# A change to a kernel

A Trainium2 kernel in raw Bass for eight cores. Each change is traced through the code before it is run; then its result is given, and at the end why.

## The inputs

From the reference program:

~~~python
D_MODEL = 1024
BATCH = 8
SEQ = 4096
DEPTH = 1
DEC_BATCH = 128
DEC_SEQ = 1
PAST_LEN = 16384
N_META = 16
MIX_WIDTH = D_MODEL
ATTN_WIDTH = MIX_WIDTH // 2
POOL_WIDTH = MIX_WIDTH - ATTN_WIDTH
HEAD_DIM = 64
N_HEADS = ATTN_WIDTH // HEAD_DIM
N_KV_HEADS = max(1, N_HEADS // 4)
GQA_GROUP = N_HEADS // N_KV_HEADS
WINDOW = 128
BLOCK = 128
SM_SCALE = HEAD_DIM ** -0.5
POOL_WINDOWS = (2, 4, 8, 16)
N_POOL_GROUPS = len(POOL_WINDOWS)
POOL_GROUP_WIDTH = POOL_WIDTH // N_POOL_GROUPS
POOL_STATE = max(POOL_WINDOWS) - 1
D_FF = ((8 * D_MODEL // 3 + 127) // 128) * 128
CONV_WIDTH = 3
CONV_STATE = CONV_WIDTH - 1
QKV_WIDTH = (N_HEADS + 2 * N_KV_HEADS) * HEAD_DIM
IN_WIDTH = QKV_WIDTH + POOL_WIDTH
RMS_EPS = 1e-6
F32 = jnp.float32
def setup_inputs(seed: int = 0) -> dict:
    key = jax.random.key(seed)
    ks = jax.random.split(key, 24)
    def nrm(k, shape, scale):
        return jax.random.normal(k, shape, F32) * scale
    def gain(k, shape):
        return 1.0 + nrm(k, shape, 0.05)
    return {
        'x_prompt': nrm(ks[0], (BATCH, SEQ, D_MODEL), 1.0),
        'x_sample': nrm(ks[1], (DEC_BATCH, DEC_SEQ, D_MODEL), 1.0),
        'cache_k': nrm(ks[2], (DEPTH, DEC_BATCH, WINDOW, N_KV_HEADS, HEAD_DIM), 1.0),
        'cache_v': nrm(ks[3], (DEPTH, DEC_BATCH, WINDOW, N_KV_HEADS, HEAD_DIM), 1.0),
        'state_pool': nrm(ks[4], (DEPTH, DEC_BATCH, POOL_STATE, POOL_WIDTH), 1.0),
        'state_conv': nrm(ks[5], (DEPTH, DEC_BATCH, CONV_STATE, 2 * D_FF), 1.0),
        'meta': nrm(ks[6], (N_META, D_MODEL), 1.0),
        'w_in': nrm(ks[7], (DEPTH, D_MODEL, IN_WIDTH), D_MODEL ** -0.5),
        'b_in': nrm(ks[8], (DEPTH, IN_WIDTH), 0.02),
        'sinks': nrm(ks[9], (DEPTH, N_HEADS), 1.0),
        'w_pool': nrm(ks[10], (DEPTH, N_POOL_GROUPS, POOL_GROUP_WIDTH, POOL_GROUP_WIDTH), POOL_GROUP_WIDTH ** -0.5),
        'pool_scale': 1.0 + nrm(ks[11], (DEPTH, POOL_WIDTH), 0.1),
        'g_attn_out': gain(ks[12], (DEPTH, ATTN_WIDTH)),
        'g_pool_out': gain(ks[13], (DEPTH, POOL_WIDTH)),
        'w_o': nrm(ks[14], (DEPTH, MIX_WIDTH, D_MODEL), MIX_WIDTH ** -0.5),
        'g_pre_mix': gain(ks[15], (DEPTH, D_MODEL)),
        'g_post_mix': gain(ks[16], (DEPTH, D_MODEL)),
        'g_pre_ffn': gain(ks[17], (DEPTH, D_MODEL)),
        'g_post_ffn': gain(ks[18], (DEPTH, D_MODEL)),
        'w_up': nrm(ks[19], (DEPTH, D_MODEL, 2 * D_FF), D_MODEL ** -0.5),
        'conv_w': nrm(ks[20], (DEPTH, CONV_WIDTH, 2 * D_FF), CONV_WIDTH ** -0.5),
        'conv_b': nrm(ks[21], (DEPTH, 2 * D_FF), 0.02),
        'w_down': nrm(ks[22], (DEPTH, D_FF, D_MODEL), D_FF ** -0.5),
    }
~~~

## The kernel

This version passes the check below. Parts that the changes do not touch are left out, as marked.

~~~python
import contextlib
import numpy as np
import concourse.bass as bass
import concourse.mybir as mybir
from concourse.bass_utils import run_bass_kernel_spmd
F32 = mybir.dt.float32
BF16 = mybir.dt.bfloat16
AF = mybir.ActivationFunctionType
ALU = mybir.AluOpType
AX = mybir.AxisListType
D = 1024
NIN = 1280
DFF = 2816
# ... lines 14 to 25 left out
class Banks:
    def __init__(self):
        self.freed_by = {}
    def claim(self, bank, sem, value):
        before = self.freed_by.get(bank)
        self.freed_by[bank] = (sem, value)
        return before
def build_program():
# ... lines 34 to 78 left out
    with contextlib.ExitStack() as top:
        t = Names()
        s = Names()
        def sb(stack, name, shape, dtype):
            return stack.enter_context(nc.sbuf_tensor(name, list(shape), dtype))
        def ring(stack, name, shape, dtype, n):
            return [sb(stack, "%s%d" % (name, i), shape, dtype) for i in range(n)]
        def sem(name):
            return top.enter_context(nc.semaphore(name))
        t.ps = top.enter_context(nc.psum_tensor("ps", [128, 8, 512], F32))
# ... lines 89 to 92 left out
        t.stat = ring(top, "stat", [128, 8], F32, 8)
        W_up01 = sb(top, "W_up01", [128, 24576], BF16)
        W_in = sb(top, "W_in", [128, 8 * NIN], BF16)
        t.W_up = [W_up01[:, 0:12288].rearrange("p (c h n) -> p c h n", c=8, h=2),
                  W_up01[:, 12288:24576].rearrange("p (c h n) -> p c h n", c=8, h=2),
                  W_in[:].rearrange("p (c h n) -> p c h n", c=8, h=2)]
        t.W_in = W_in[:].rearrange("p (c n) -> p c n", c=8)
        xT1 = sb(top, "xT1", [128, 8, 512], BF16)
        t.x1nT = xT1
        t.z = ring(top, "z", [128, D], F32, 2)
        t.ytmp = t.z
        b0 = sb(top, "block0", [128, 1024], F32)
        t.g_pre_ffn_bc = b0
        t.q0T = b0[:, 0:256].bitcast(BF16).rearrange("p (i n) -> p i n", i=4)
        t.dd0 = b0[:, 256:512].bitcast(BF16).rearrange("p (g n) -> p g n", g=4)
        t.U0 = b0[:, 512:640].rearrange("p (g n) -> p g n", g=4)
        t.A0 = b0[:, 640:768].rearrange("p (g n) -> p g n", g=4)
        t.sel = b0[:, 768:896].rearrange("p (r g b) -> p r g b", r=2, g=4)
        t.q0z = b0[:, 896:1024].rearrange("p (h b) -> p h b", h=8)
        early = W_up01[:].bitcast(F32)
        t.stage = [early[:, i * 1280:(i + 1) * 1280] for i in range(4)]
        t.Kc = early[:, 5120:7168].rearrange("p (b c) -> p b c", b=NS)
        t.Vc = early[:, 7168:9216].rearrange("p (b c) -> p b c", b=NS)
        t.KT = early[:, 9216:11264]
        t.spl = early[:, 11264:12288].rearrange("p (r c) -> p r c", r=2)
        s.bar = sem("bar")
        s.dve = sem("dve_step")
        s.pl = sem("pool_step")
        s.out = sem("d_out")
        s.out_p = sem("d_out_pool")
        s.a_xb = sem("a_xb")
        s.a_xT = sem("a_xT")
        s.a_tr = sem("a_tr")
# ... lines 126 to 131 stand in the diff
        s.probs = sem("probs")
        s.qk = sem("qk")
        s.pt0_sb = sem("pt0_sb")
        s.pt1_sb = sem("pt1_sb")
        s.pt_tr = sem("pt_tr")
        s.attn = sem("attn")
        s.pv = sem("pv")
        s.dd0 = sem("dd0")
        s.dd = sem("dd")
        s.wpool = sem("wpool")
        s.mix_p = sem("mix_p")
        s.pool_mm = sem("pool_mm")
        s.mix_a = sem("mix_a")
        s.mixT = sem("mixT")
        s.g_tr = sem("g_tr")
        s.wo_ready = sem("wo_ready")
        s.z = sem("z")
        s.wo_mm = sem("wo_mm")
        s.d_kc = sem("d_kc")
        s.kt_sb = sem("kt_sb")
        s.kt_tr = sem("kt_tr")
        s.q0z = sem("q0z")
        s.qk0 = sem("qk0")
        s.s_sb = sem("s_sb")
        s.s_mm = sem("s_mm")
        s.s_all = sem("s_all")
        s.d_spl = sem("d_spl")
        s.s_norm = sem("s_norm")
        s.s_pt = sem("s_pt")
        s.d_vc = sem("d_vc")
        s.s_ot = sem("s_ot")
        s.s_out = sem("s_out")
# ... lines 164 to 244 left out
        with contextlib.ExitStack() as s1:
# ... lines 246 to 253 left out
            t.b_v = sb(s1, "b_v", [128, 128], F32)
            t.b_k = sb(s1, "b_k", [128, 128], F32)
            t.g_post_mix_bc = sb(s1, "g_post_mix_bc", [128, D], F32)
            t.B = sb(s1, "B", [128, 8, 256], BF16)
            t.cinv = sb(s1, "cinv", [128, 4, 16], F32)
            t.ssq = ring(s1, "ssq", [128, 4], F32, 6)
            t.x = ring(s1, "x", [128, D], F32, 4)
            t.xb = ring(s1, "xb", [128, D], BF16, 2)
            t.xT = [sb(s1, "xT0", [128, 8, 512], BF16), xT1]
            t.qT = ring(s1, "qT", [128, 4, 512], BF16, 2)
            t.kT = ring(s1, "kT", [128, 640], BF16, 2)
            t.uT = sb(s1, "uT", [128, 4, HAL + 512], F32)
            t.win = ring(s1, "win", [128, HAL + 512], F32, 3)
            t.win_tmp = sb(s1, "win_tmp", [128, HAL + 512], F32)
            t.dd = ring(s1, "dd", [128, 4, 512], BF16, 2)
            t.v = ring(s1, "v", [128, 128], BF16, 12)
            t.kv_out = sb(s1, "kv_out", [128, 256], F32)
            t.mx = ring(s1, "mx", [128, 8], F32, 2)
            t.nm = ring(s1, "nm", [128, 8], F32, 2)
            t.den = ring(s1, "den", [128, 8], F32, 2)
            t.sd = ring(s1, "sd", [128, 8], F32, 2)
            t.es = ring(s1, "es", [128, 8], F32, 2)
            t.rd = ring(s1, "rd", [128, 8], F32, 2)
            t.P = ring(s1, "P", [128, 4, 256], BF16, 2)
            t.PT = ring(s1, "PT", [128, 8, 128], BF16, 2)
            t.attn = ring(s1, "attn_sb", [128, 512], F32, 2)
            t.mix_in = ring(s1, "mix_in", [128, D], BF16, 2)
# ... lines 281 to 312 left out
            st.ring = {}
# ... lines 314 to 323 left out
        with contextlib.ExitStack() as s2:
# ... lines 325 to 329 left out
            t.ssq2 = ring(s2, "ssq_f", [128, 4], F32, 8)
# ... lines 331 to 345 left out
            ffn_dve(nc.vector, t, s, st)
            ffn_pool(nc.gpsimd, d, t, s, st)
            ffn_sp(nc.sync, d, t, s, st)
            nc.sync.wait_ge(s.out, 16 * st.out)
            nc.gpsimd.wait_ge(s.out_p, 16 * st.out_p)
    return nc
def stage_end(nc, s, st, n):
    nc.sync.wait_ge(s.out, 16 * st.out)
    nc.sync.wait_ge(s.out_p, 16 * st.out_p)
    nc.tensor.drain().then_inc(s.bar, 1)
    nc.scalar.drain().then_inc(s.bar, 1)
    nc.vector.drain().then_inc(s.bar, 1)
    nc.sync.drain().then_inc(s.bar, 1)
    nc.scalar.wait_ge(s.bar, 4 * n)
    nc.vector.wait_ge(s.bar, 4 * n)
    nc.gpsimd.wait_ge(s.bar, 4 * n)
    nc.sync.wait_ge(s.bar, 4 * n)
def bank(t, i):
    return t.ps[:, i, :]
def bank_bf(t, i):
    return t.ps[:, i, :].bitcast(BF16).rearrange("p (c t) -> p c t", c=8)
def mean_sq(e, t, s, st, out, in_, n, done):
    e.tensor_scalar(out=out, in0=in_, scalar1=1.0 / n, scalar2=EPS, op0=ALU.mult, op1=ALU.add).then_inc(done, 1)
ORD = list(range(1, 13)) + [0] + list(range(13, 33))
POS = {B: p for p, B in enumerate(ORD)}
NSLOT = len(ORD)
FIRST_CHUNKS = ("k", "q0", "q1", "q2", "q3", "u3", "u2", "u1", "u0")
CHUNKS = ("k", "q0", "q1", "u3", "u2", "u1", "u0", "q2", "q3")
PARTS = ((("k",), ("q0",), ("q1",)), (("u3",), ("u2",), ("u1",)), (("u0",), ("v1",), ("q2",)), (("q3",), ("v2", "v3"), ("v4",)))
GROUP_ORDER = (3, 2, 1, 0)
TRB, PTB, PVB = 0, 5, 6
PTBS = (PTB, TRB)
# ... lines 378 to 388 stand in the diff
    B = ORD[p]
    if B == 0 or super_of(B) == 8:
        return None, None
    return super_of(B) + 1, (B - 1) % 4
def norm_of_slot(p):
    B = ORD[p]
    return B + 8 if 0 < B <= 28 else None
def norm_after_slot(p):
    for n in range(p + 1, NSLOT):
        if norm_of_slot(n) is not None:
            return norm_of_slot(n) if norm_of_slot(p) is not None or p < 0 else None
    return None
def heads(half, j):
    return (4 * j + 2 * half, 4 * j + 2 * half + 1)
def ring_bank(st, key, sem, value):
    return take_bank(st, key, RING[len(st.ring) % 3], sem, value)
def take_bank(st, key, bk, sem, value):
    st.ring[key] = bk
    return bk, st.banks.claim(bk, sem, value)
def parts_of(p):
    sn, bi = next_super(p)
    return (sn, ((), (), ())) if sn is None else (sn, PARTS[bi])
def mix_pe(pe, t, s, st):
    claim = st.banks.claim
    def wait_bank(before):
        if before:
            pe.wait_ge(before[0], before[1])
    def a_tr(a):
        pe.wait_ge(s.a_xb, a + 1)
        wait_bank(claim(TRB, s.a_xT, a + 1))
        for c in range(8):
            ins = pe.transpose(out=bank_bf(t, TRB)[:, c, :], in_=t.xb[a % 2][:, c * 128:(c + 1) * 128], identity=t.ident_b[:])
        ins.then_inc(s.a_tr, 1)
    def project(sn, name, bk=None):
        c0 = {"k": 512}.get(name) if name == "k" else 128 * int(name[1]) + (768 if name[0] == "u" else 0)
        n = chunk_no(sn, name)
        pe.wait_ge(s.a_xT, 4 * sn + 1)
        bk, before = ring_bank(st, (sn, name), s.g_ev, n + 1) if bk is None else take_bank(st, (sn, name), bk, s.g_ev, n + 1)
        wait_bank(before)
        for c in range(8):
            ins = pe.matmul(out=bank(t, bk), lhsT=t.W_in[:, c, c0:c0 + 128], rhs=t.xT[sn % 2][:, c, :], start=(c == 0), stop=(c == 7))
        ins.then_inc(s.g_mm, 1)
    def values(B, bk=None):
        sn, bi = super_of(B), (B - 1) % 4
        pe.wait_ge(s.a_xT, B + 1)
        if bi == 2 and B > 4:
# ... lines 435 to 441 stand in the diff
        for c in range(8):
            ins = pe.matmul(out=bank(t, bk)[:, v0:v0 + c1 - c0], lhsT=t.xT[sn % 2][:, c, bi * 128:(bi + 1) * 128], rhs=t.W_in[:, c, c0:c1],
                            start=(c == 0), stop=(c == 7))
        ins.then_inc(s.v_mm, 1)
    def qk(p, half):
        B = ORD[p]
        if B > 0:
            sn, bi = super_of(B), (B - 1) % 4
            pe.wait_ge(s.g_ev, chunk_no(sn, ("q1", "q3")[half]) + 1)
            pe.wait_ge(s.k_halo, sn)
        if p == 0:
            pe.wait_ge(s.d_bias, 16)
        k0 = 240 if B == 0 else 0
        for g in range(2):
            wait_bank(claim(QKB[g], s.probs, 8 * p + 4 * half + 2 * g + 2))
            h = heads(half, g)[0]
            pe.matmul(out=bank(t, QKB[g]).rearrange("p (i k) -> p i k", i=2)[:, :, k0:256], lhsT=t.ident_b[:],
                      rhs=t.B[:, h:h + 2, k0:256], start=True, stop=False)
        for i in range(2):
            for g in range(2):
                gs = slice(64 * g, 64 * g + 64)
                ch = 2 * half + i
                if B == 0:
                    ins = pe.matmul(out=bank(t, QKB[g])[:, i * 256 + 240:i * 256 + 256], lhsT=t.q0T[gs, ch, :], rhs=t.k0m[gs, :],
                                    start=False, stop=(i == 1))
                else:
                    ins = pe.matmul(out=bank(t, QKB[g])[:, i * 256:(i + 1) * 256], lhsT=t.qT[sn % 2][gs, ch, bi * 128:(bi + 1) * 128],
                                    rhs=t.kT[sn % 2][gs, bi * 128:bi * 128 + 256], start=False, stop=(i == 1))
        ins.then_inc(s.qk, 1)
    def pt(p, half):
        pe.wait_ge(s.probs, 8 * p + 4 * half + 4)
        wait_bank(claim(PTBS[half], s.pt0_sb if half == 0 else s.pt1_sb, p + 1))
# ... lines 474 to 477 left out
    def pv(p):
        B = ORD[p]
        if B > 0:
            pe.wait_ge(s.v_sb, B)
        pe.wait_ge(s.pt0_sb, p + 1)
        pe.wait_ge(s.pt1_sb, p + 1)
        wait_bank(claim(PVB, s.attn, p + 1))
        for half in range(2):
            for n in range(4):
                h = heads(half, n // 2)[n % 2]
                for kb in (1,) if B == 0 else (0, 1):
                    v = t.v0 if B == 0 or B + kb == 1 else t.v[(B - 1 + kb) % 12]
                    ins = pe.matmul(out=bank(t, PVB)[:, h * 64:(h + 1) * 64], lhsT=t.PT[half][:, 2 * n + kb, :],
                                    rhs=v[:, (h // 4) * 64:(h // 4 + 1) * 64], start=(kb == 0 or B == 0), stop=(kb == 1))
        ins.then_inc(s.pv, 1)
    def pool_mm(p):
        B = ORD[p]
        if B == 0:
            pe.wait_ge(s.dd0, 5)
            dd = t.dd0
        else:
            pe.wait_ge(s.dd, 4 * super_of(B))
            dd = t.dd[super_of(B) % 2][:, :, ((B - 1) % 4) * 128:((B - 1) % 4 + 1) * 128]
        if p == 0:
            pe.wait_ge(s.wpool, 1)
        wait_bank(claim(PVB, s.mix_p, p + 1))
        for g in range(4):
            ins = pe.matmul(out=bank(t, PVB)[:, g * 128:(g + 1) * 128], lhsT=dd[:, g, :], rhs=t.W_pool[:, g, :], start=True, stop=True)
        ins.then_inc(s.pool_mm, 1)
    def e_tr(p):
        pe.wait_ge(s.mix_a, p + 1)
        pe.wait_ge(s.mix_p, p + 1)
        wait_bank(claim(PVB, s.mixT, p + 1))
        for c in range(8):
            ins = pe.transpose(out=bank_bf(t, PVB)[:, c, :], in_=t.mix_in[p % 2][:, c * 128:(c + 1) * 128], identity=t.ident_b[:])
        ins.then_inc(s.g_tr, 1)
    def wo(p, half):
        if half == 0:
# ... lines 516 to 522 stand in the diff
                            start=(c == 0), stop=(c == 7))
        ins.then_inc(s.wo_mm, 1)
    def sample(p):
        k = p - 1
        if 0 <= k < 4:
            pe.wait_ge(s.d_kc, 16)
            wait_bank(claim(TRB, s.kt_sb, k + 1))
            for i in range(4):
                ins = pe.transpose(out=bank(t, TRB)[:, i * 128:(i + 1) * 128], in_=t.Kc[:, 4 * k + i, :], identity=t.ident_f[:])
            ins.then_inc(s.kt_tr, 1)
        elif k == 4:
            pe.wait_ge(s.kt_sb, 4)
            pe.wait_ge(s.q0z, 8)
            pe.wait_ge(s.qk0, 1)
            wait_bank(claim(TRB, s.s_sb, 2))
            for b in range(NS):
                pe.matmul(out=bank(t, TRB)[:, 0:128].rearrange("p (h b) -> p h b", b=NS)[:, :, b], lhsT=t.KT[:, b * 128:(b + 1) * 128],
                          rhs=t.q0z[:, :, b], start=True, stop=True)
            pe.matmul(out=bank(t, TRB)[:, 128:129], lhsT=t.qk0[:], rhs=t.ones[:], start=True, stop=True).then_inc(s.s_mm, 1)
        elif k == 5:
            pe.wait_ge(s.s_sb, 2)
            wait_bank(claim(TRB, s.s_all, 1))
            pe.transpose(out=bank(t, TRB)[:, 0:128], in_=t.St[:], identity=t.ident_f[:]).then_inc(s.s_mm, 1)
        elif k == 6:
            pe.wait_ge(s.d_spl, 48)
            wait_bank(claim(TRB, s.dd0, 5))
            for g in range(4):
                for r in range(2):
                    ins = pe.matmul(out=bank(t, TRB)[:, g * NS:(g + 1) * NS], lhsT=t.spl[0:120, r, g * 128:(g + 1) * 128],
                                    rhs=t.sel[0:120, r, g, :], start=(r == 0), stop=(r == 1))
            ins.then_inc(s.s_mm, 1)
        elif k == 7:
# ... lines 555 to 581 left out
    claim(PTB, s.cw_sb, 1)
    for i in range(4):
        ins = pe.transpose(out=bank(t, PTB)[:, i * 44:(i + 1) * 44], in_=t.cw_in[0:44, i, :], identity=t.ident_f[0:44, 0:44])
# ... lines 585 to 598 left out
    for i, c0 in enumerate((512, 0, 128, 256)):
        for c in range(8):
            ins = pe.matmul(out=bank(t, 4)[:, i * 128:(i + 1) * 128], lhsT=t.W_in[:, c, c0:c0 + 128], rhs=x0[:, c, :],
# ... lines 602 to 608 left out
    claim(PTB, s.z0, 1)
    for c in range(8):
        ins = pe.matmul(out=bank(t, PTB)[:, 0:256], lhsT=x0[:, c, :], rhs=t.W_in[:, c, 512:768], start=(c == 0), stop=(c == 7))
# ... lines 612 to 629 left out
    for B in range(1, 5):
# ... lines 631 to 633 left out
    for p in range(NSLOT):
        sn, parts = parts_of(p)
        def part(i):
            for x in parts[i]:
                if x[0] == "v":
                    values(4 * (sn - 1) + int(x[1]), PARTB[i])
                else:
                    project(sn, x, PARTB[i])
        pt(p, 0)
        part(0)
        pt(p, 1)
        if p > 0:
            wo(p - 1, 0)
        pv(p)
        sample(p)
        if p + 1 < NSLOT:
            qk(p + 1, 1)
        pool_mm(p)
        if p > 0:
            wo(p - 1, 1)
        part(1)
        if norm_of_slot(p) is not None:
            a_tr(norm_of_slot(p))
        part(2)
        if p + 2 < NSLOT:
            qk(p + 2, 0)
        e_tr(p)
    wo(NSLOT - 1, 0)
    wo(NSLOT - 1, 1)
def mix_act(act, d, t, s, st):
# ... lines 664 to 668 left out
    def evacuate(sn, name):
        n = chunk_no(sn, name)
        ps = bank(t, st.ring[(sn, name)])
# ... lines 672 to 681 left out
        act.activation(out=out, in_=ps, func=AF.Identity, bias=bias, scale=scale).then_inc(s.g_ev, 1)
    def exps(p, half, js):
        B = ORD[p]
# ... lines 685 to 712 left out
    def f_sq_pool(p):
        act.wait_ge(s.pool_mm, p + 1)
        act.activation(out=t.mix_in[p % 2][:, 512:1024], in_=bank(t, PVB), func=AF.Square,
                       accum_out=t.ssq[2 + p % 2][:, 1:2]).then_inc(s.f_sq, 1)
    def mix_in_pool(p):
        act.wait_ge(s.f_rstd, p + 1)
        act.activation(out=t.mix_in[p % 2][:, 512:1024], in_=bank(t, PVB), func=AF.Copy,
                       scale=t.stat[2 + p % 2][:, 3:4]).then_inc(s.mix_p, 1)
    def g_sq(p, half):
# ... lines 722 to 727 left out
        act.activation(out=t.z[p % 2][:, half * 512:(half + 1) * 512], in_=bank(t, st.ring[("wo", p, half)]), func=AF.Square,
# ... lines 729 to 752 left out
    for g in range(4):
        ps = bank(t, 3)[:, g * 128:(g + 1) * 128]
        act.activation(out=t.U0[:, g, 16:32], in_=ps[:, 112:128], func=AF.Identity, bias=t.fm[:, 6 + g:7 + g], scale=1.0).then_inc(s.u0, 1)
        act.activation(out=t.us0[:, g, :], in_=ps[:, 0:16], func=AF.Identity, bias=t.fm[:, 6 + g:7 + g], scale=1.0).then_inc(s.u0, 1)
    act.wait_ge(s.z_mm, 2)
    act.wait_ge(s.q0_zero, 1)
    ps = bank(t, 4)[:, 0:128]
    act.activation(out=t.kT[1][:, 0:128], in_=ps, func=AF.Identity, bias=t.fm[:, 4:5], scale=1.0).then_inc(s.k_halo, 1)
    act.activation(out=t.k0m[:], in_=ps[:, 112:128], func=AF.Identity, bias=t.fm[:, 4:5], scale=1.0)
    act.activation(out=t.k0f[:], in_=ps[:, 0:16], func=AF.Identity, bias=t.fm[:, 4:5], scale=1.0).then_inc(s.k0f, 1)
    for i in range(4):
        ps = bank(t, 6)[:, 0:128] if i == 3 else bank(t, 4)[:, 128 * (i + 1):128 * (i + 2)]
        if i == 3:
            act.wait_ge(s.z_mm, 3)
        act.activation(out=t.q0T[:, i, :], in_=ps, func=AF.Identity, bias=t.fmq[:, i:i + 1], scale=0.125)
        for g in range(2):
            gs = slice(64 * g, 64 * g + 64)
            act.activation(out=t.q0z[gs, 4 * g + i, :], in_=ps[gs, 0:16], func=AF.Identity, bias=t.fm[gs, i:i + 1],
# ... lines 771 to 786 left out
    for p in range(NSLOT):
        sn, parts = parts_of(p)
        def part(i):
            for x in parts[i]:
                if x[0] != "v":
                    evacuate(sn, x)
        if p + 1 < NSLOT:
            exps(p + 1, 0, (0,))
        pt_evac(p)
        if p + 1 < NSLOT:
            exps(p + 1, 0, (1,))
        part(0)
        if p > 0:
            g_sq(p - 1, 0)
        if norm_after_slot(p) is not None:
# ... lines 802 to 805 left out
        if p + 1 < NSLOT:
# ... lines 807 to 809 left out
        part(1)
        mix_in_pool(p)
        part(2)
        if p + 1 < NSLOT:
            sink_exp(p + 1)
    g_sq(NSLOT - 1, 0)
    g_sq(NSLOT - 1, 1)
def mix_dve(dve, t, s, st):
    def step(ins):
        st.dve += 1
        ins.then_inc(s.dve, 1)
        dve.wait_ge(s.dve, st.dve)
    def a_mean(a):
        dve.wait_ge(s.a_sq, a + 1)
        mean_sq(dve, t, s, st, t.stat[a % 2][:, 0:1], t.ssq[a % 2][:, 0:1], D, s.a_ms)
    def a_scale(a):
        dve.wait_ge(s.a_rstd, a + 1)
        if a > 32:
            dve.wait_ge(s.d_gpre, 16)
            dve.scalar_tensor_tensor(out=t.xb[a % 2][:], in0=t.x[a % 4][:], scalar=t.stat[a % 2][:, 1:2], in1=t.g_pre_ffn_bc[:],
                                     op0=ALU.mult, op1=ALU.mult).then_inc(s.a_xb, 1)
            return
        dve.tensor_scalar(out=t.xb[a % 2][:], in0=t.x[a % 4][:], scalar1=t.stat[a % 2][:, 1:2], scalar2=None,
                          op0=ALU.mult).then_inc(s.a_xb, 1)
    def a_evac(a):
        dve.wait_ge(s.a_tr, a + 1)
        if a == 0:
            out = t.x0T[:]
        else:
            sn, bi = super_of(a), (a - 1) % 4
            if sn > 2:
                dve.wait_ge(s.v_mm, 4 * (sn - 2))
            out = t.xT[sn % 2][:, :, bi * 128:(bi + 1) * 128]
        dve.tensor_copy(out=out, in_=bank_bf(t, TRB)).then_inc(s.a_xT, 1)
    def v_evac(B):
        dve.wait_ge(s.v_mm, B + 1 if B > 4 and (B - 1) % 4 == 1 else B)
# ... lines 846 to 857 stand in the diff
        h = heads(half, j)[0]
        dve.wait_ge(s.qk, 2 * p + half + 1)
        if p >= 2 and half == 0 and j == 0:
            dve.wait_ge(s.sd, p - 1)
            dve.wait_ge(s.probs, 8 * (p - 1))
        step(dve.tensor_reduce(out=t.mx[p % 2][:, h:h + 2], in_=bank(t, QKB[j]).rearrange("p (i k) -> p i k", i=2)[:, :, k0:256],
                               axis=AX.X, op=ALU.max))
        dve.tensor_scalar(out=t.nm[p % 2][:, h:h + 1], in0=t.mx[p % 2][:, h:h + 1], scalar1=-1.0, scalar2=t.nsink[:, h:h + 1],
                          op0=ALU.mult, op1=ALU.min)
        dve.tensor_scalar(out=t.nm[p % 2][:, h + 1:h + 2], in0=t.mx[p % 2][:, h + 1:h + 2], scalar1=-1.0, scalar2=t.nsink[:, h + 1:h + 2],
                          op0=ALU.mult, op1=ALU.min).then_inc(s.scores, 1)
    def recip(p):
        dve.wait_ge(s.den, p + 1)
        dve.reciprocal(out=t.rd[p % 2][:], in_=t.den[p % 2][:]).then_inc(s.rd, 1)
    def pt_evac(p):
        dve.wait_ge(s.pt_tr, 2 * p + 1)
        if p > 0:
            dve.wait_ge(s.pv, p)
        dve.tensor_copy(out=t.PT[0][:], in_=bank_bf(t, PTB)).then_inc(s.pt0_sb, 1)
    def attn(p):
        dve.wait_ge(s.pv, p + 1)
        dve.wait_ge(s.rd, p + 1)
        if p >= 2:
            dve.wait_ge(s.mix_a, p - 1)
        dve.tensor_tensor(out=t.attn[p % 2][:].rearrange("p (h e) -> p h e", h=8),
                          in0=bank(t, PVB).rearrange("p (h e) -> p h e", h=8),
                          in1=t.rd[p % 2][:].unsqueeze(2).to_broadcast([128, 8, 64]), op=ALU.mult).then_inc(s.attn, 1)
        if ORD[p] == 0:
            dve.wait_ge(s.d_attns, 128)
            dve.wait_ge(s.attn, p + 1)
            dve.tensor_copy(out=t.attn[p % 2][0:NS, :], in_=t.attn0[0:NS, :]).then_inc(s.attn_s, 1)
    def diff(sn, idx):
        w = 4 * (sn - 1) + idx
        g = GROUP_ORDER[idx]
        dve.wait_ge(s.win_sum, w + 1)
        if idx == 0 and sn > 2:
            dve.wait_ge(s.pool_mm, POS[4 * (sn - 2)] + 1)
        dve.scalar_tensor_tensor(out=t.dd[sn % 2][:, g, :], in0=t.win[w % 3][:, HAL:HAL + 512], scalar=1.0 / POOL_W[g],
                                 in1=t.uT[:, g, HAL:HAL + 512], op0=ALU.mult, op1=ALU.subtract).then_inc(s.dd, 1)
# ... lines 897 to 903 left out
    def mixT(p):
# ... lines 905 to 907 left out
        dve.tensor_copy(out=t.mixT[:], in_=bank_bf(t, PVB)).then_inc(s.mixT, 1)
    def g_mean(p):
        q = t.ssq[4 + p % 2]
        dve.wait_ge(s.g_sq, 2 * p + 2)
        step(dve.tensor_tensor(out=q[:, 2:3], in0=q[:, 0:1], in1=q[:, 1:2], op=ALU.add))
        mean_sq(dve, t, s, st, t.stat[4 + p % 2][:, 0:1], q[:, 2:3], D, s.g_ms)
    def z_out(p):
        dve.wait_ge(s.g_rstd, p + 1)
        if p == 0:
            dve.wait_ge(s.d_gpm, 16)
        for half in range(2):
            dve.scalar_tensor_tensor(out=t.z[p % 2][:, half * 512:(half + 1) * 512], in0=bank(t, st.ring[("wo", p, half)]),
                                     scalar=t.stat[4 + p % 2][:, 1:2], in1=t.g_post_mix_bc[:, half * 512:(half + 1) * 512],
                                     op0=ALU.mult, op1=ALU.mult).then_inc(s.z, 1)
    def sample(p):
        k = p - 1
        if k == 0:
            dve.wait_ge(s.dd0_zero, 1)
            for g in range(4):
                dve.wait_ge(s.sum0, (1, 2, 3, 4)[g])
                src = (t.A0, t.B0, t.C0, t.E0)[g]
                step(dve.tensor_tensor(out=t.d0[:], in0=src[:, 16:32] if g == 3 else src[:, 0, 16:32], in1=t.cinv[:, g, :], op=ALU.mult))
# ... lines 930 to 941 left out
        elif k == 5:
# ... lines 943 to 945 left out
            dve.scalar_tensor_tensor(out=t.Sall[:, 0:128], in0=bank(t, TRB)[:, 0:128], scalar=0.125, in1=t.sbias[:, 0:128], op0=ALU.mult,
                                     op1=ALU.add).then_inc(s.s_all, 1)
            step(dve.scalar_tensor_tensor(out=t.Sall[:, 128:129], in0=t.sm[:, 7:8], scalar=0.125, in1=t.sbias[:, 128:129], op0=ALU.mult,
                                          op1=ALU.add))
            step(dve.tensor_reduce(out=t.sm[:, 0:1], in_=t.Sall[:], axis=AX.X, op=ALU.max))
            step(dve.tensor_tensor(out=t.sm[:, 1:2], in0=t.sm[:, 0:1], in1=t.sink_hb[:], op=ALU.max))
            dve.tensor_scalar(out=t.sm[:, 2:3], in0=t.sm[:, 1:2], scalar1=-1.0, scalar2=None, op0=ALU.mult).then_inc(s.s_max, 1)
        elif k == 6:
            dve.wait_ge(s.s_mm, 3)
            step(dve.tensor_tensor(out=t.ws0[:].rearrange("p g b -> p (g b)"), in0=bank(t, TRB)[:, 0:64],
                                   in1=t.us0[:].rearrange("p g b -> p (g b)"), op=ALU.add))
# ... lines 957 to 962 left out
            step(dve.tensor_tensor(out=t.sm[:, 5:6], in0=t.sm[:, 3:4], in1=t.sm[:, 4:5], op=ALU.add))
            step(dve.reciprocal(out=t.sm[:, 6:7], in_=t.sm[:, 5:6]))
            dve.tensor_scalar(out=t.Pm[:], in0=t.Pm[:], scalar1=t.sm[:, 6:7], scalar2=None, op0=ALU.mult).then_inc(s.s_norm, 1)
        elif k == 9:
# ... lines 967 to 969 left out
            for g in range(2):
                gs = slice(64 * g, 64 * g + 64)
                dve.scalar_tensor_tensor(out=t.o_hb[gs, :], in0=t.vn_hb[gs, :], scalar=t.Pm[gs, 128:129], in1=bank(t, TRB)[gs, 64 * g:64 * g + 64],
                                         op0=ALU.mult, op1=ALU.add).then_inc(s.s_out, 1)
# ... lines 974 to 1017 left out
    dve.tensor_copy(out=t.cwb[:].rearrange("p c i -> p i c"), in_=bank(t, PTB)[:, 0:176].rearrange("p (i c) -> p i c", i=4)).then_inc(s.cw_sb, 1)
    step(dve.tensor_reduce(out=t.meta_rows[:], in_=t.ident_f[:, 112:128], axis=AX.X, op=ALU.add))
# ... lines 1020 to 1027 left out
    dve.tensor_tensor(out=t.z0[:, 0:256], in0=bank(t, PTB)[:, 0:256], in1=t.b_kvu[:, 0:256], op=ALU.add).then_inc(s.z0, 1)
    a_scale(4)
    dve.wait_ge(s.z_mm, 5)
    dve.tensor_tensor(out=t.z0[:, 256:768], in0=bank(t, 7), in1=t.b_kvu[:, 256:768], op=ALU.add).then_inc(s.z0, 1)
# ... lines 1032 to 1034 left out
    step(dve.tensor_copy(out=t.b_k[:], in_=t.b_kvu[:, 0:128]))
    dve.wait_ge(s.d_const, 80)
    dve.tensor_scalar(out=t.nsink[:], in0=t.sink_bc[:], scalar1=-1.0, scalar2=None, op0=ALU.mult).then_inc(s.fm, 1)
    dve.tensor_tensor(out=t.W_pool[:].rearrange("p g e -> p (g e)"), in0=t.wp_in[:], in1=t.ps_bc[:], op=ALU.mult).then_inc(s.wpool, 1)
    dve.wait_ge(s.wpool, 1)
    dve.wait_ge(s.fm, 3)
    for a in range(5, 9):
        a_mean(a)
        scale_wo(2 * a - 10)
        a_scale(a)
        scale_wo(2 * a - 9)
        if a == 8:
            for B in range(1, 5):
                v_evac(B)
        a_evac(a)
        if a < 7:
            for j in range(2):
                score(0, a - 5, j)
    a_mean(9)
    diff(1, 0)
    for p in range(NSLOT):
        sn, parts = parts_of(p)
        B = ORD[p]
        bi = (B - 1) % 4 if B > 0 else None
        def part(i):
            for x in parts[i]:
                if x[0] == "v":
                    v_evac(4 * (sn - 1) + int(x[1]))
        if p + 1 < NSLOT:
            score(p + 1, 0, 0)
        pt_evac(p)
        if p > 0:
# ... lines 1067 to 1072 stand in the diff
        if p == 0:
# ... lines 1074 to 1082 stand in the diff
        f_mean(p)
        if sn is not None and bi == 2:
            diff(sn, 0)
        if sn is not None and bi == 3:
            diff(sn, 1)
        mix_in_attn(p)
        part(1)
        if p > 0:
# ... lines 1091 to 1105 stand in the diff
    return 16 * sum(2 if ORD[x] == 0 else 1 for x in range(p % 2, p + 1, 2))
def mix_pool(pool, d, t, s, st):
    def step(ins):
        st.pl += 1
        ins.then_inc(s.pl, 1)
        pool.wait_ge(s.pl, st.pl)
    def power(out, in_, n, done):
        m = t.mhalf[:] if n == 1 else t.mhalf[:].to_broadcast([128, n])
        pool.tensor_tensor(out=out, in0=in_, in1=m, op=ALU.pow).then_inc(done, 1)
    def a_pow(a):
        pool.wait_ge(s.a_ms, a + 1)
        power(t.stat[a % 2][:, 1:2], t.stat[a % 2][:, 0:1], 1, s.a_rstd)
    def f_pow(p):
        pool.wait_ge(s.f_ms, p + 1)
        power(t.stat[2 + p % 2][:, 2:4], t.stat[2 + p % 2][:, 0:2], 2, s.f_rstd)
    def g_pow(p):
        pool.wait_ge(s.g_ms, p + 1)
        power(t.stat[4 + p % 2][:, 1:2], t.stat[4 + p % 2][:, 0:1], 1, s.g_rstd)
    def sink_diff(p):
        pool.wait_ge(s.scores, 4 * p + 4)
        if p >= 2:
            pool.wait_ge(s.es, p - 1)
        pool.tensor_tensor(out=t.sd[p % 2][:], in0=t.nm[p % 2][:], in1=t.nsink[:], op=ALU.subtract).then_inc(s.sd, 1)
    def den_sum(p):
        pool.wait_ge(s.probs, 8 * p + 8)
        pool.wait_ge(s.es, p + 1)
        pool.tensor_tensor(out=t.den[p % 2][:], in0=t.den[p % 2][:], in1=t.es[p % 2][:], op=ALU.add).then_inc(s.den, 1)
    def store(p):
        B = ORD[p]
        z = t.z[p % 2]
        pool.wait_ge(s.z, 2 * p + 2)
        if B == 0:
            pool.wait_ge(s.d_fillb, 32)
            pool.dma_start(out=d.x1[0:NS, :], in_=z[0:NS, :], accum_op=ALU.add).then_inc(s.d_z[p % 2], 16)
            pool.dma_start(out=d.x1[112:128, :], in_=z[112:128, :], accum_op=ALU.add).then_inc(s.d_z[p % 2], 16)
        else:
            sn = super_of(B)
            pool.wait_ge(s.d_fill[sn % 2], 16 * ((sn + 1) // 2))
            pool.dma_start(out=d.y_prompt[(B - 1) * 128:B * 128, :], in_=z[:], accum_op=ALU.add).then_inc(s.d_z[p % 2], 16)
    def sums(sn, idx):
# ... lines 1146 to 1153 left out
        for k in range(g + 1):
            dst = R if (g - k) % 2 == 0 else X
            lo, sh = (1, 3, 7, 15)[k], 1 << k
            ins = pool.tensor_tensor(out=dst[:, lo:528], in0=src[:, lo:528], in1=src[:, lo - sh:528 - sh], op=ALU.add)
# ... lines 1158 to 1160 left out
            else:
                step(ins)
# ... lines 1163 to 1170 left out
    def block0_sums():
        pool.tensor_tensor(out=t.A0[:, :, 1:32], in0=t.U0[:, :, 1:32], in1=t.U0[:, :, 0:31], op=ALU.add).then_inc(s.sum0, 1)
        pool.wait_ge(s.sum0, 1)
        pool.tensor_tensor(out=t.B0[:, :, 3:32], in0=t.A0[:, 1:4, 3:32], in1=t.A0[:, 1:4, 1:30], op=ALU.add).then_inc(s.sum0, 1)
        pool.wait_ge(s.sum0, 2)
        pool.tensor_tensor(out=t.C0[:, :, 7:32], in0=t.B0[:, 1:3, 7:32], in1=t.B0[:, 1:3, 3:28], op=ALU.add).then_inc(s.sum0, 1)
        pool.wait_ge(s.sum0, 3)
        pool.tensor_tensor(out=t.E0[:, 15:32], in0=t.C0[:, 1, 15:32], in1=t.C0[:, 1, 7:24], op=ALU.add).then_inc(s.sum0, 1)
    def load_up_part(q, r):
        j0, j1 = WUP_GROUPS[q]
        hv, c = r // 4, 2 * (r % 4)
        c0, c1 = hv * DFF + j0 * 128, hv * DFF + j1 * 128
        pool.dma_start(out=t.W_up[q][:, c:c + 2, hv, :],
                       in_=d.w_up[c * 128:(c + 2) * 128, c0:c1].rearrange("(c p) n -> p c n", p=128)).then_inc(s.d_wup[q], 16)
# ... lines 1185 to 1210 left out
    for p in range(NSLOT):
        sn, bi = next_super(p)
        B = ORD[p]
# ... lines 1214 to 1217 left out
        f_pow(p)
        if p + 1 < NSLOT:
            sink_diff(p + 1)
        if p > 0:
            g_pow(p - 1)
        if norm_after_slot(p) is not None:
            a_pow(norm_after_slot(p))
        if p > 0:
            store(p - 1)
        if p + 1 < NSLOT:
            den_sum(p + 1)
        if p == 0:
            pool.dma_start(out=t.Vc[:], in_=d.cv.rearrange("b k c -> k b c")).then_inc(s.d_vc, 16)
        if sn is not None:
            if bi == 0:
                halos(sn)
            elif bi == 1:
                sums(sn, 0)
            elif bi == 2:
                sums(sn, 1)
                sums(sn, 2)
            else:
                sums(sn, 3)
        if 13 <= p < 29:
            if p == 13:
                pool.wait_ge(s.attn_s, 1)
            load_up_part((p - 13) // 8, (p - 13) % 8)
        elif p >= 29:
            if p == 29:
                pool.wait_ge(s.v_mm, 32)
            load_up_part(2, 2 * (p - 29))
            load_up_part(2, 2 * (p - 29) + 1)
# ... lines 1250 to 1256 stand in the diff
    last = NSLOT - 1
    g_pow(last)
    store(last)
def mix_sp(sp, d, t, s, st):
    def load_x(a):
        if a >= 4:
            sp.wait_ge(s.a_xb, a - 3)
        sp.dma_start(out=t.x[a % 4][:], in_=d.xp[(a - 1) * 128:a * 128, :]).then_inc(s.d_x[a % 4], 16)
    def load_win(c):
        if c >= 4:
            sp.wait_ge(s.win, 2 * (c - 3))
        sp.dma_start(out=t.stage[c % 4][:], in_=d.w_in[c * 128:(c + 1) * 128, :]).then_inc(s.d_win[c % 4], 16)
    def load_wo(c):
        sp.wait_ge(s.win, 2 * (c + 5)) if c < 4 else sp.wait_ge(s.wo_ready, c - 3)
        sp.dma_start(out=t.stage[c % 4][:, 0:1024], in_=d.w_o[c * 128:(c + 1) * 128, :]).then_inc(s.d_wo[c % 4], 16)
    def prefill(sn):
        if sn > 2:
            sp.wait_ge(s.d_fill[sn % 2], 16 * ((sn - 1) // 2))
        sp.dma_start(out=d.y_prompt[(sn - 1) * 512:sn * 512, :], in_=d.xp[(sn - 1) * 512:sn * 512, :]).then_inc(s.d_fill[sn % 2], 16)
    load_win(0)
    load_win(1)
    sp.dma_start(out=t.ident_f[:], in_=d.c_ident).then_inc(s.d_ident, 16)
    sp.dma_start(out=t.rows[0:4, 0:64], in_=d.b_in[:, 0:256].rearrange("o (i e) -> (o i) e", i=4)).then_inc(s.d_rows, 16)
    sp.dma_start(out=t.rows[0:4, 64:128], in_=d.b_in[:, 256:512].rearrange("o (i e) -> (o i) e", i=4)).then_inc(s.d_rows, 16)
    sp.dma_start(out=t.rows[4:10, :], in_=d.b_in[:, 512:1280].rearrange("o (i e) -> (o i) e", i=6)).then_inc(s.d_rows, 16)
    sp.dma_start(out=t.rows[10:18, :], in_=d.g_pre_mix.rearrange("o (i e) -> (o i) e", i=8)).then_inc(s.d_rows, 16)
    sp.dma_start(out=t.rows[18:22, :], in_=d.g_attn.rearrange("o (i e) -> (o i) e", i=4)).then_inc(s.d_rows, 16)
    sp.dma_start(out=t.rows[22:26, :], in_=d.g_pool.rearrange("o (i e) -> (o i) e", i=4)).then_inc(s.d_rows, 16)
    sp.wait_ge(s.x_zero, 1)
    sp.dma_start(out=t.x[0][0:NS, :], in_=d.xs).then_inc(s.d_x[0], 16)
    sp.dma_start(out=t.x[0][112:128, :], in_=d.meta).then_inc(s.d_x[0], 16)
    load_win(2)
# ... lines 1289 to 1298 left out
    sp.dma_start(out=t.b_v[:], in_=d.b_in[:, 640:768].partition_broadcast(128)).then_inc(s.d_const, 16)
# ... lines 1300 to 1355 left out
MINI = NWIN * 4
# ... lines 1357 to 1360 left out
GV = ((0, 1), (2, 3))
# ... lines 1362 to 1372 left out
def ffn_pe(pe, t, s, st):
    claim = st.banks.claim
    def norm_tr(n):
        M = norm_rows(n)
        pe.wait_ge(s.n_xb, n - 3)
        before = claim(TR2[n % 2], s.n_xT, n - 3)
        pe.wait_ge(before[0], before[1])
# ... lines 1380 to 1383 left out
    def up(w, j):
# ... lines 1385 to 1388 left out
        for hv in range(2):
            bk = GV[k % 2][hv]
            before = claim(bk, s.conv, 4 * k + 3 + hv)
            pe.wait_ge(before[0], before[1])
            for c in range(8):
                ins = pe.matmul(out=bank(t, bk), lhsT=up_weights(t, hv, j, c), rhs=t.x1nT[:, c, :],
                                start=(c == 0), stop=(c == 7))
            ins.then_inc(s.up_mm, 1)
    def down(w, i, j0=0, j1=NJ):
        n = 4 * w + i
        M = tail_rows(n)
        for half in range(2):
            bk = tail_banks(n)[half]
            if j0 == 0:
                before = claim(bk, s.t_y, 2 * n + half + 1)
                pe.wait_ge(before[0], before[1])
            for j in range(j0, j1):
# ... lines 1406 to 1409 left out
                ins = pe.matmul(out=bank(t, bk)[0:M, :], lhsT=t.a_sb[:, j, i * 128:i * 128 + M],
# ... lines 1411 to 1413 left out
    def mini_up():
        for m in range(2):
            k = NWIN * NJ + m
            for hv in range(2):
                bk = GV[k % 2][hv]
                before = claim(bk, s.m_conv, 2 * m + hv + 1)
                pe.wait_ge(before[0], before[1])
                for jj in range(11):
                    for c in range(8):
                        ins = pe.matmul(out=bank(t, bk)[:, jj * MCOLS:(jj + 1) * MCOLS], lhsT=up_weights(t, hv, 11 * m + jj, c),
                                        rhs=t.x1nT_m[:, c, :], start=(c == 0), stop=(c == 7))
                ins.then_inc(s.up_mm, 1)
    def mini_down():
        pe.wait_ge(s.a_mul, NWIN * NJ + 2)
        for half in range(2):
            bk = tail_banks(MINI)[half]
            before = claim(bk, s.t_y, 2 * MINI + half + 1)
            pe.wait_ge(before[0], before[1])
            for j in range(NJ):
                ins = pe.matmul(out=bank(t, bk)[0:32, :], lhsT=t.a_m[:, j, :], rhs=t.W_dn[:, j, half * 512:(half + 1) * 512],
# ... lines 1434 to 1464 left out
def ffn_act(act, t, s):
# ... lines 1466 to 1485 left out
    def tail_sq(n, half):
# ... lines 1487 to 1489 left out
        elif half == 0:
            act.wait_ge(s.d_z[n % 2], z_dmas(NSLOT - 1 - (NSLOT - 1 - n) % 2))
# ... lines 1492 to 1524 left out
        for half in range(2):
# ... lines 1526 to 1528 left out
def ffn_dve(dve, t, s, st):
# ... lines 1530 to 1546 left out
    def conv(w, j):
        k = w * NJ + j
        for i in (1, 0):
            for hv in range(2):
# ... lines 1551 to 1555 left out
                dve.scalar_tensor_tensor(out=c, in0=bank(t, GV[k % 2][hv])[:, i:i + WOUT], scalar=t.cwb[:, hv * NJ + j, i:i + 1],
                                         in1=c, op0=ALU.mult, op1=ALU.add).then_inc(s.conv, 1)
    def tail_mean(n):
# ... lines 1559 to 1562 left out
        dve.tensor_tensor(out=q[0:M, 2:3], in0=q[0:M, 0:1], in1=q[0:M, 1:2], op=ALU.add).then_inc(s.dve, 1)
# ... lines 1564 to 1575 left out
    def mini_conv(m, hv):
        ch = hv * NJ + 11 * m
        P = mini_bank(t, m, hv)
        S = t.sc_sb2[:, ch:ch + 11, :].rearrange("p j (b i) -> p j i b", i=2)
# ... lines 1580 to 1583 left out
        def step(ins):
            st.dve += 1
            ins.then_inc(s.dve, 1)
            dve.wait_ge(s.dve, st.dve)
        dve.wait_ge(s.m_up, 2 * m + hv + 1)
        dve.wait_ge(s.a_mul, NWIN * NJ - 1 + m)
        step(dve.tensor_tensor(out=C, in0=P[:, :, 2:MCOLS], in1=weight(2, 32), op=ALU.mult))
        for i in (1, 0):
            step(dve.tensor_tensor(out=X[:, :, 0:16], in0=P[:, :, i:i + 16], in1=weight(i, 16), op=ALU.mult))
            step(dve.tensor_tensor(out=X[:, :, 16:32], in0=S[:, :, i, :], in1=weight(i, 16), op=ALU.mult))
            step(dve.tensor_tensor(out=C, in0=C, in1=X, op=ALU.add))
        dve.tensor_tensor(out=C, in0=C, in1=weight(3, 32), op=ALU.add).then_inc(s.m_conv, 1)
# ... lines 1596 to 1632 left out
def ffn_pool(pool, d, t, s, st):
# ... lines 1634 to 1643 left out
    def store(n):
# ... lines 1645 to 1647 left out
        if n == MINI:
            pool.wait_ge(s.d_ys, 16)
            pool.dma_start(out=d.y_prompt[SEQ - 16:SEQ, :], in_=y[0:16, :], accum_op=ALU.add).then_inc(s.d_y[n % 2], 16)
            pool.dma_start(out=d.y_sample, in_=y[16:32, :], accum_op=ALU.add).then_inc(s.d_y[n % 2], 16)
        else:
# ... lines 1653 to 1655 left out
            pool.dma_start(out=d.y_prompt[r:r + M, :], in_=y[0:M, :], accum_op=ALU.add).then_inc(s.d_y[n % 2], 16)
# ... lines 1657 to 1665 left out
    for hv in range(2):
        c0, c1 = hv * DFF + j0 * 128, hv * DFF + j1 * 128
        pool.dma_start(out=t.W_up[3][:, :, hv, :], in_=d.w_up[:, c0:c1].rearrange("(c p) n -> p c n", p=128)).then_inc(s.d_wup[3], 16)
# ... lines 1669 to 1699 left out
def ffn_sp(sp, d, t, s, st):
# ... lines 1701 to 1711 left out
    sp.wait_ge(s.d_z[0], z_dmas(NSLOT - 1))
    sp.wait_ge(s.d_z[1], z_dmas(NSLOT - 2))
# ... lines 1714 to 1816 left out
~~~

## The check

Each version is built for the chip and then run in the instruction-level simulator with its race detector on. The run must end, and the outputs must be finite and agree with the reference within bounds. A version can fail by a data race, a semaphore race, a deadlock, NaN or inf, wrong values, a read of memory that it has not written, or a refusal by the build. The simulator fills memory that was never written with NaN and refuses most reads of bytes that still belong to an earlier tile.

## Change 1, to the kernel above

~~~diff
--- before.py
+++ after.py
@@ -126,6 +126,7 @@
         s.g_ev = sem("g_ev")
         s.g_mm = sem("g_mm")
         s.v_sb = sem("v_sb")
+        s.kv_rows = sem("kv_rows")
         s.v_mm = sem("v_mm")
         s.k_halo = sem("k_halo")
         s.d_bias = sem("d_bias")
@@ -378,11 +379,17 @@
 QKB = (3, 4)
 RING = (1, 2, 7)
 WOB = (1, 2)
-PARTB = (2, PTB, 7)
+PARTB = (7, PTB, 7)
 def super_of(B):
     return (B - 1) // 4 + 1
 def chunk_no(s, name):
     return 9 * (s - 1) + (FIRST_CHUNKS if s == 1 else CHUNKS).index(name)
+def wo_bank(p, half):
+    if p < 29:
+        return WOB[half]
+    return (PTB, PVB)[half] if p == NSLOT - 1 else (7, 1, 2)[(2 * (p - 29) + half) % 3]
+def late(p):
+    return p >= 29
 def v_column(B):
     return 128 if B > 4 and (B - 1) % 4 == 2 else 0
 def next_super(p):
@@ -435,7 +442,7 @@
             st.ring[("v", B)] = bk
             claim(bk, s.v_sb, B)
         else:
-            bk, before = ring_bank(st, ("v", B), s.v_sb, B) if bk is None else take_bank(st, ("v", B), bk, s.v_sb, B)
+            bk, before = ring_bank(st, ("v", B), s.v_sb, B) if bk is None else take_bank(st, ("v", B), bk, *((s.kv_rows, 2) if B == 32 else (s.v_sb, B)))
             wait_bank(before)
         c0, c1 = (512, 768) if B == 32 else (640, 768)
         v0 = v_column(B)
@@ -516,7 +523,7 @@
             pe.wait_ge(s.mixT, p + 1)
         if p == 0 and half == 0:
             pe.wait_ge(s.wo_ready, 8)
-        bk, before = take_bank(st, ("wo", p, half), (WOB if p < NSLOT - 1 else (PTB, PVB))[half], s.z, 2 * p + half + 1)
+        bk, before = take_bank(st, ("wo", p, half), wo_bank(p, half), s.z, 2 * p + half + 1)
         wait_bank(before)
         for c in range(8):
             ins = pe.matmul(out=bank(t, bk), lhsT=t.mixT[:, c, :], rhs=t.W_o[:, c, half * 512:(half + 1) * 512],
@@ -846,12 +853,12 @@
         ps = bank(t, st.ring[("v", B)])[:, v_column(B):]
         if B > 12:
             dve.wait_ge(s.pv, POS[B - 11] + 1)
-        if B == 32:
-            step(dve.tensor_tensor(out=t.kv_out[:, 128:256], in0=ps[:, 128:256], in1=t.b_v[:], op=ALU.add))
-            step(dve.tensor_tensor(out=t.kv_out[:, 0:128], in0=ps[:, 0:128], in1=t.b_k[:], op=ALU.add))
-            dve.tensor_copy(out=t.v[B % 12][:], in_=t.kv_out[:, 128:256]).then_inc(s.v_sb, 1)
-        else:
-            dve.tensor_tensor(out=t.v[B % 12][:], in0=ps[:, 0:128], in1=t.b_v[:], op=ALU.add).then_inc(s.v_sb, 1)
+        c0 = 128 if B == 32 else 0
+        dve.tensor_tensor(out=t.v[B % 12][:], in0=ps[:, c0:c0 + 128], in1=t.b_v[:], op=ALU.add).then_inc(s.v_sb, 1)
+    def kv_rows():
+        ps = bank(t, st.ring[("v", 32)])
+        dve.tensor_tensor(out=t.kv_out[:, 128:256], in0=ps[:, 128:256], in1=t.b_v[:], op=ALU.add).then_inc(s.kv_rows, 1)
+        dve.tensor_tensor(out=t.kv_out[:, 0:128], in0=ps[:, 0:128], in1=t.b_k[:], op=ALU.add).then_inc(s.kv_rows, 1)
     def score(p, half, j):
         B = ORD[p]
         k0 = 240 if B == 0 else 112 if B == 1 else 0
@@ -1067,6 +1074,8 @@
             mixT(p - 1)
         if p + 1 < NSLOT:
             score(p + 1, 0, 1)
+        if p > 1 and late(p - 1):
+            z_out(p - 2)
         if norm_of_slot(p) is not None:
             a_scale(norm_of_slot(p))
         recip(p)
@@ -1074,9 +1083,13 @@
             diff(1, 1)
             diff(1, 2)
         if bi == 0:
+            if p > 0:
+                diff(super_of(B), 2)
             diff(super_of(B), 3)
         attn(p)
         sample(p)
+        if p == 29:
+            kv_rows()
         if p + 1 < NSLOT:
             score(p + 1, 1, 0)
             score(p + 1, 1, 1)
@@ -1091,15 +1104,14 @@
             g_mean(p - 1)
         if norm_of_slot(p) is not None:
             a_evac(norm_of_slot(p))
+        part(2)
+        if p > 0 and not late(p):
+            z_out(p - 1)
         if norm_after_slot(p) is not None:
             a_mean(norm_after_slot(p))
-        if p > 0:
-            z_out(p - 1)
-        if sn is not None and bi == 3:
-            diff(sn, 2)
-        part(2)
     last = NSLOT - 1
     mixT(last)
+    z_out(last - 1)
     g_mean(last)
     z_out(last)
 def z_dmas(p):
@@ -1250,7 +1262,7 @@
         if p == POS[30]:
             pool.wait_ge(s.pp_sb, 1)
             pool.dma_start(out=d.pool_prompt, in_=t.pp_sb[0:15, :]).then_inc(s.out_p, 16)
-            pool.wait_ge(s.v_sb, 32)
+            pool.wait_ge(s.kv_rows, 2)
             pool.dma_start(out=d.k_prompt, in_=t.kv_out[:, 0:128]).then_inc(s.out_p, 16)
             pool.dma_start(out=d.v_prompt, in_=t.kv_out[:, 128:256]).then_inc(s.out_p, 16)
             st.out_p += 3
~~~

### Trace

1. Hunks in order.
- A new semaphore `s.kv_rows`.
- `PARTB` goes from (2, PTB, 7) to (7, PTB, 7). `wo_bank` gives banks 1, 2 for p<29; 7,1 for p=29; 2,7 for p=30; 1,2 for p=31; PTB,PVB for p=32. `late(p)` is p>=29.
- `values(32)` claims its bank against `(s.kv_rows, 2)`.
- `wo` uses `wo_bank`.
- `v_evac(32)` writes `t.v` directly; `kv_rows()` writes `t.kv_out`.
- DVE gains `z_out(p - 2)` in late slots, `diff(super_of(B), 2)` at bi==0 and `kv_rows()` at p==29. `part(2)` and `z_out(p-1)` move ahead of `a_mean`, the old `diff(sn, 2)` goes, and `z_out(last - 1)` enters the epilogue.
- Pool waits for `s.kv_rows` 2 instead of `s.v_sb` 32.

2. Is every `z_out` issued once, in order? Slots 1..28 run `z_out(p-1)`: 0..27. Slot 29 runs neither form, since `late(29)` is true and `late(28)` false. Slots 30, 31, 32 run 28, 29, 30. The epilogue runs 31, then 32. All 33 run in rising order, so every `s.z` target 2p+half+1 keeps its meaning.

3. Bank 7 now carries part(0) and part(2). In slot 3 (B=4, sn=2) q3 takes bank 7 with `s.g_ev`; v4 (B=8) takes it next and waits for that `g_ev`, which ACT raises in part(0), ahead of its own part(2). In slot 4 part(0) "k" waits for `s.v_sb` 8, raised by DVE's part(2) in slot 3. In a chunk slot such as 1, u3 then u1 follow each other by `g_ev`. ACT evacuates part(2) of slot p after `mix_in_pool(p)`, which needs only pool_mm(p), f_mean(p) and f_pow(p), all in slot p. PE's part(0) of slot p+1 is therefore never needed for its own release. At p=0 the claim chains to the prologue's last owner of bank 7, whichever it is.

4. Banks 1 and 2 for p<29: wo(p-1,0) in slot p waits for `s.z` of z_out(p-2), issued by DVE at the end of slot p-1. That needs g_pow(p-2), on Pool in slot p-1, which needs g_mean(p-2) earlier on DVE. No cycle.

5. The tail by hand.
- Slot 30: wo(29,0) takes bank 7, last held by v32, and waits for `kv_rows` 2, raised by DVE in slot 29. wo(29,1) takes bank 1 and waits for z 57, from z_out(28) in DVE slot 30.
- Slot 31: wo(30,0) takes bank 2, z 58, from slot 30. wo(30,1) takes bank 7, z 59, from z_out(29) in DVE slot 31.
- Slot 32: wo(31,0) takes bank 1, z 60. wo(31,1) takes bank 2, z 61, from z_out(30) in DVE slot 32.
- End: wo(32) takes PTB and PVB, released by pt0_sb 33 and mixT 33.

Does the late z_out stand behind something that needs the same wo? In slot 31 DVE first runs score(32,0,0), pt_evac(31), mixT(30), score(32,0,1). These need qk(32,0) from PE slot 30, pt(31,0), e_tr(30) from PE slot 30, and none needs wo(30,1). The cycle does not form.

6. Could Pool lock against DVE? Pool slot p runs g_pow(p-1), store(p-1), then den_sum(p+1). For p=30, store(29) waits for `s.z` 60 from DVE slot 31, and den_sum(31) is held behind it. DVE in slot 31 reaches z_out(29) before `recip(31)`, the reader of `s.den` 32. Its predecessors there ask Pool for `sd` 31 (`score(32,0,0)`) and indirectly f_pow(30) for e_tr(30); sink_diff(30) ran in Pool slot 29, f_pow(30) at the head of slot 30. z_out(29) asks for g_rstd 30, from g_pow(29), ahead of store(29). Had z_out been placed after recip this would lock; the printed order avoids it. For p=32, store(31) is met by the epilogue, after g_pow(31) in the same Pool slot.

7. The z, stat and ssq rings. z_out(28) in slot 30 writes z[0]; g_sq(29) on ACT writes z[1]. g_sq(30) reuses z[0] in ACT slot 31, after store(28), which on DVE depends on nothing later than slot 30. The guard lines of g_sq are left out. stat[4]: g_pow(30) follows store(28), hence z_out(28), on Pool. g_mean(30) in slot 31 follows z_out(28) in slot 30, and that one waited for g_rstd 29, so the earlier power has read column 0.

8. `kv_rows`. It reads bank 7 at `st.ring[("v", 32)]`, columns 0:256; `v_column(32)` is (31)%4=3, so 0, and W_in columns 512:768 put k in 0:128 and v in 128:256. Is the product finished? `v_evac(32)` in slot 28 waited for `v_mm` 32 on the same engine. Is the bank intact through slot 29? `parts_of(29)` is empty and wo(28) uses 1, 2; the next owner waits for `kv_rows`. One PSUM input and one SBUF input, as the Trainium skill's PSUM page allows. The two writes go to disjoint columns. Pool at p=30 waits for both before the two DMAs, and the increments come from one engine.

9. `v_evac(32)` takes ps[:,128:256] + b_v into `t.v[8]`, the same value as the old copy through kv_out. The removed `step` waits served only that read-after-write. The WAR wait `s.pv >= POS[21]+1` stays.

10. `diff(S,2)` moves from the end of the bi==3 slot to bi==0 of the next block, before `diff(S,3)`. Order stays 0,1,2,3; at p=0 the printed `diff(1,2)` covers S=1, and `if p > 0` avoids a second. S=2 runs at B=5, S=4 at B=13, after block 0. Pool's sums(S,2) ran two slots earlier. sums(S,3) shares window slot w%3 with idx 0, not idx 2; sums(S+1,1), next user of idx 2's window, comes at bi==2. u1(S+1) overwrites group 1 at bi==1, later than this diff; its wait is in lines left out, but the increment count is unchanged. pool_mm at bi==0 waits for 4S, met before attn on DVE.

11. `a_mean` now follows z_out(p-1). Pool runs g_pow(p-1), then a_pow, then store(p-1). z_out needs g_pow only, then a_mean feeds a_pow: linear. part(2) in front needs v4's matmul, after a_tr, whose a_scale and a_evac are earlier in the slot. This closes too.

12. Stage 2 claims inherit `s.z` 62, 63, 64 on banks 7, 1, 2, all of which z_out reaches. One more semaphore is small against the 256 on the core, of which some are reserved, though the total is not printed.

13. Weighing: nothing fails on the printed lines. The riskiest new access is the late z_out with Pool's store standing ahead of den_sum, closed by `z_out(p - 2)` preceding `recip(p)`; next is kv_rows' late read of bank 7, closed by `(s.kv_rows, 2) if B == 32`. The forecast is a pass; what remains is the unseen guards in g_sq and evacuate.

Verdict before the run: it passes the check (chance of passing: 86 in 100).

### Result

The version passed the check. It also gave the right result on a Trainium2 chip.

## Why change 1 passed

A near version failed with a data race:

~~~text
PsumBankConflict: PSUM bank conflict (core 0): DVE READ(ps) and the earlier Activation READ(ps) both use PSUM bank 7, partitions 0-31, and nothing orders them: the earlier instruction is Activation instruction #576 and engine DVE is only synchronized with Activation instructions through #573.
Prior Instruction I-6011 : ACT Activation out=[dt.bfloat16@qT0_set+1536:[[2048, 128], [1, 512]]] in=[dt.float32@ps_set+3584:[[4096, 128], [1, 512]], dt.float32@fmq_set+3:[[4, 128], [1, 1]], 0.125, 0] func=ActivationFunctionType.Identity  update:S[g_ev]++1
[cut]
~~~

From that version to this one:

~~~diff
--- before.py
+++ after.py
@@ -386,7 +386,7 @@
     return 9 * (s - 1) + (FIRST_CHUNKS if s == 1 else CHUNKS).index(name)
 def wo_bank(p, half):
-    if p < 28:
+    if p < 29:
         return WOB[half]
-    return (PTB, PVB)[half] if p == NSLOT - 1 else (7, 1, 2)[(2 * (p - 28) + half) % 3]
+    return (PTB, PVB)[half] if p == NSLOT - 1 else (7, 1, 2)[(2 * (p - 29) + half) % 3]
 def late(p):
     return p >= 29
@@ -1089,5 +1089,5 @@
         attn(p)
         sample(p)
-        if p == 28:
+        if p == 29:
             kv_rows()
         if p + 1 < NSLOT:
~~~

The place most easily broken is `kv_rows()`, which has no wait of its own. It reads the bank of `st.ring[("v", 32)]`, bank 7, and relies on DVE having passed the `s.v_mm` 32 wait in `v_evac(32)`. In slot 28 (B=28, bi 3) bank 7 holds q3 from part(0), then v32 from part(2). `if p == 29:` puts the read one slot after `v_evac(32)`.

The near version had `if p == 28:` in that spot, after `sample(p)` but before `part(2)`. Its read of bank 7 could meet ACT's evacuation of q3, and nothing made it wait for v32. The message fits: Activation reads `ps_set+3584` (bank 7) into `qT0_set+1536`, chunk 3 of an even superblock, with bias `fmq` column 3. It does not name the DVE instruction, but only `kv_rows` fits: every other DVE read of bank 7 after such a q3 follows a `v_mm` wait in DVE's order, and PE starts that v product only after q3's `g_ev`. The rule that two engines must not use one PSUM bank unordered comes from the message and the Trainium skill's PSUM page.

The `wo_bank` shift belongs with it (inferred, not run). Had wo(28,0) kept bank 7, PE in slot 29 would wait for `kv_rows` 2 ahead of pv(29), while DVE reaches `kv_rows` only after attn(29), which needs pv(29). In this version wo(29,0), in slot 30, is the first to wait for it.

The trace in hindsight. The forecast was right. Step 8 decided it: `v_evac(32)` in slot 28 "waited for `v_mm` 32 on the same engine", and wo(28) stays on banks 1 and 2. Step 6 rightly closed the late `z_out` ahead of `recip`.

As to step 9: Pool's old wait for `s.v_sb` 32 also covered `kv_out[:, 0:128]`; `s.kv_rows` 2 takes that over. Step 10 is false in "ran two slots earlier" for S=4: sums(4,2) is in slot 10 and diff(4,2) in slot 13, three slots.

Steps 7 and 10 rested partly on left-out guards of `g_sq` and the u1 evacuation; the pass settles these for the simulator, and this version was also right on a chip.

To carry over. When a PSUM read is split off and deferred without a wait of its own, check that it stands after the waited read in its engine's program order, and that the bank's next writer does not wait for it ahead of work the reader needs.
